# A change to a kernel

A Trainium2 kernel in raw Bass. Each change is traced through the code before it is run; then its result is given, and at the end why.

## The inputs

From the reference program:

~~~python
D_MODEL = 1024
BATCH = 1
SEQ = 256
DEPTH = 2
A_HEADS = 4
A_KEY_DIM = 128
A_VAL_DIM = 128
A_KEY_WIDTH = A_HEADS * A_KEY_DIM
A_WIDTH = A_HEADS * A_VAL_DIM
HGRN_CHUNK = 64
B_WIDTH = D_MODEL - A_WIDTH
B_BLOCKS = 8
B_BLOCK_DIM = B_WIDTH // B_BLOCKS
B_CONV = 4
RG_C = 8.0
C_HEADS = 16
C_HEAD_DIM = D_MODEL // C_HEADS
Q_BLOCK = 128
D_FF = 2816
FFN_CONV = 3
EPS = 1e-6
N_EVEN = (DEPTH + 1) // 2
N_ODD = DEPTH // 2
EVEN_SIZES = (A_KEY_WIDTH, A_KEY_WIDTH, A_WIDTH, A_WIDTH, B_WIDTH, B_WIDTH)
EVEN_IN = sum(EVEN_SIZES)
ODD_SIZES = (D_MODEL, D_MODEL, D_MODEL, C_HEADS)
ODD_IN = sum(ODD_SIZES)
N_MIXERS = 2
N_EVEN_2 = (DEPTH + 1) // 2
N_ODD_2 = DEPTH // 2
MLA_HEADS = 16
QK_NOPE = 64
QK_ROPE = 32
V_DIM = 64
Q_LORA = 384
KV_LORA = 256
MLA_IN = Q_LORA + KV_LORA + QK_ROPE
ROPE_THETA = 10000.0
NEG_INF = -1e30
S5_GROUP = 16
S5_GROUPS = D_MODEL // S5_GROUP
S5_STATE = 64
DT_MIN = 0.001
DT_MAX = 0.1
N_EXPERTS = 8
TOP_K = 2
D_FF_EXPERT = 3584
def setup_inputs(seed=0):
    out = dict(first_inputs(seed))
    for name, value in second_inputs(seed + 1).items():
        if name != "x":
            out[name + "_2"] = value
    return out
def setup_inputs(seed=0):
    import zlib
    import numpy as np
    out = dict(_drawn_inputs(seed))
    spreads = {}
    factors = {'hgrn_lb_logits': 4.924,
     'rg_ba': 8.0,
     'rg_bx': 8.0,
     'ffn_conv_b': 3.364,
     'mix_norm_2': 2.893,
     'mla_q_norm_2': 8.0,
     'mla_kv_norm_2': 5.224,
     's5_lambda_re_2': 64.0,
     's5_lambda_im_2': 26.824,
     's5_log_dt_2': 39.2,
     's5_b_re_2': 59.384,
     's5_b_im_2': 50.248,
     's5_c_re_2': 29.936,
     's5_c_im_2': 51.24,
     'ffn_norm_2': 3.825}
    for name, (base, spread) in spreads.items():
        noise = np.random.default_rng([zlib.crc32(name.encode()), seed]).standard_normal(out[name].shape)
        drawn = base * np.exp(spread * noise) if base else spread * noise
        out[name] = __import__('jax').numpy.asarray(drawn.astype(out[name].dtype))
    for name, factor in factors.items():
        out[name] = (out[name] * factor).astype(out[name].dtype)
    return out
~~~

## The kernel

This version passes the check below. Parts that the changes do not touch are left out, as marked.

~~~python
from contextlib import ExitStack
import numpy as np
import concourse.bass as bass
from concourse import mybir
P = 128
T = 256
D = 1024
KD = D // P
HEADS = 16
HD = D // HEADS
ROPE = 32
EPS = 1e-6
NEG = -1e30
A_HEADS = 4
CHUNK = 64
# ... lines 16 to 19 left out
FF_TILES = FF // P
EXPERTS = 8
FE = 3584
FE_TILES = FE // P
# ... lines 24 to 26 left out
SLOTS = 4
SLOT = 6144
UNIT_TILES = 6
# ... lines 30 to 36 stand in the diff
FT_UNIT = 2
STRIP = 64
F32 = mybir.dt.float32
# ... lines 40 to 43 left out
TURN_B = float(np.float32(np.floor((2 * np.pi - TURN_A) * 2.0**21) / 2.0**21))
# ... lines 45 to 79 left out
FT0, _t = {}, 0
for _name, _c in FFN.items():
    FT0[_name] = _t
    _t += _c
NORMS = [("n1", 8), ("n2", 8), ("n3", 8), ("n4", 8), ("n5", 8), ("n6", 8), ("n7", 8),
# ... lines 85 to 114 left out
CST = {}
# ... lines 116 to 127 left out
    def wait(self, n=None):
        self.eng.wait_ge(self.sem, self.n if n is None else n)
def build_program(nc, a):
    ctx = ExitStack()
    with ctx:
# ... lines 133 to 157 left out
        col = sb("col", [P, 32])
        crowded = sb("crowded", [P, 1], mybir.dt.int32)
        pos_i = sb("pos_i", [1, T], mybir.dt.int32)
        rows_in = nc.dram_tensor("rows_in", (EXPERTS * T, D), F32, kind="Internal").ap()
        rows_out = nc.dram_tensor("rows_out", ((EXPERTS + 2) * CAP, D), F32, kind="Internal").ap()
        ident = cst[:, CST["ident"]:CST["ident"] + P]
        mask = cst[:, CST["mask"]:CST["mask"] + P]
# ... lines 165 to 167 left out
        before = cst[:, CST["before"]:CST["before"] + P]
        pair_row = cst[:, CST["pair"]:CST["pair"] + PAIRS]
        iota8 = cst[:, CST["iota8"]:CST["iota8"] + 8]
        def v(name, i, n=1):
            return vec[:, VEC[name] + i:VEC[name] + i + n]
        def part(start, tiles=1):
            return scr[:, start * T:(start + tiles) * T]
        ps = ctx.enter_context(nc.psum_tensor("ps", [P, 8, 512], F32))
# ... lines 176 to 192 left out
            return tok[:, n // 2, n % 2 * 512:n % 2 * 512 + 512]
        def y_sum(d):
# ... lines 195 to 200 stand in the diff
        lead_act, lead_dve = sem("lead_act"), sem("lead_dve")
        s5_loaded = sem("s5_loaded")
# ... lines 203 to 217 left out
        up_ready = sem("up_ready")
# ... lines 219 to 223 left out
        hid_ready = sem("hid_ready")
# ... lines 225 to 233 left out
        at = {n: sem("at_" + n) for n in (
            "flog", "maskmade", "biased", "fscaled", "rcol", "rcoltaken", "fbias", "logsig", "c", "vtile", "vtaken", "scores", "max", "exp", "prob",
            "pturned", "eventaken", "oddtaken", "out", "reduced", "trig", "turned", "roped")}
# ... lines 237 to 241 left out
        fin = {n: sem("fin_" + n) for n in ("tokens", "root", "row", "rowtaken", "ytaken", "yeready")}
        out_taken = sem("out_taken")
        combined, first_copied = sem("combined"), sem("first_copied")
        moe_up_loaded = [sem(f"moe_up_loaded{i}") for i in range(RING)]
        moe_down_loaded = [sem(f"moe_down_loaded{i}") for i in range(RING)]
        moe_free = sem("moe_free")
        mo = {n: sem("mo_" + n) for n in (
            "sel", "pos", "posm", "flag", "hturned", "htaken", "pick", "gathered", "xready", "place",
            "yetaken", "yturned", "yeready", "spread", "weighted", "pturned", "rows",
            "scattered", "loaded", "ystored", "returned")}
# ... lines 252 to 261 left out
        gbuf, vbuf, hid = ([part(4 * k + i) for i in range(4)] for k in range(3))
        gnorm, vnorm = ([part(24 + 2 * k + i) for i in range(2)] for k in range(2))
        UNITS = FF_TILES // FT_UNIT
# ... lines 265 to 298 left out
        tmp = part(30, 2).rearrange("p (a n) -> p a n", a=2)
        pbuf, pTs = ([scr[:, (at_ + 3 * i) * P:(at_ + 3 * i + 3) * P] for i in range(4)]
                     for at_ in (2 * 26, 2 * 32))
        halves = [part(i, 2).rearrange("p (a n) -> p a n", a=4)
                  for i in (*range(0, 12, 2), *range(20, 34, 2))]
        sv = halves[0]
# ... lines 305 to 313 stand in the diff
        posm = part(24)[:, 0:2 * 8].rearrange("p (g n) -> p g n", g=2)
        sel = part(25)[:, 0:2 * 8].rearrange("p (g n) -> p g n", g=2)
        mixd = [part(32)[:, 0:P], part(32)[:, P:2 * P]]
        s5p = part(34, 3).rearrange("p (a n) -> p a n", a=24)
        k0T = part(37).rearrange("p (q n) -> p q n", q=KD)
        abar = mixT[:].rearrange("p a n -> p (a n)").rearrange("p (r t c) -> p r t c", r=2, t=S5_TILES)
        aT = proj[:, 8:16].rearrange("p a n -> p (a n)").rearrange("p (r q n) -> p r q n", r=2, q=KD)
        caT = part(12, 8).rearrange("p (r q n) -> p r q n", r=2, q=KD)
# ... lines 322 to 331 left out
        scale_of = {"fox": 1.0, "mla": float(np.float32((HD + ROPE) ** -0.5))}
# ... lines 333 to 335 left out
        ring_slots = [(len(LOADED) - SLOTS + k) % SLOTS for k in range(2)]
        ups = [slots[ring_slots[h // 3]][:, h % 3 * UP:(h % 3 + 1) * UP] for h in range(RING)]
# ... lines 338 to 344 stand in the diff
        no_rows = mixT[0:CAP, 0:4].rearrange("p a n -> p (a n)")
        block = ctx.enter_context(nc.Block())
        @block.sync
        def _(sp):
            for g in range(2):
                sp.dma_start(xin[:, g], a["x"][g]).then_inc(x_loaded[g], 16)
            sp.dma_start(cst[:, :], a["cst"]).then_inc(small_loaded, 16)
            sp.dma_start(vec[:, :], a["vec"]).then_inc(small_loaded, 16)
            first = UNIT_TILES // 2 * KD * P
            sp.wait_ge(slot_free, 1)
            sp.dma_start(slots[0][:, 0:first], a["w_even_in"][0, :, 0:first]).then_inc(first_loaded, 16)
            sp.dma_start(slots[0][:, first:], a["w_even_in"][0, :, first:]).then_inc(slot_loaded[0], 16)
            for name in STREAM:
                sizes, u0, w = phase_units(name), UNIT0[name], a["w_" + name]
                def load(u, unit, name=name, sizes=sizes, w=w, u0=u0):
                    sp.wait_ge(slot_free, unit + u0 + 1)
                    sp.dma_start(slots[(u0 + u) % SLOTS][:, 0:sizes[u]],
                                 w[bass.ds(unit, 1), :, 0:sizes[u]].rearrange("o p n -> p (o n)")
                                 ).then_inc(slot_loaded[(u0 + u) % SLOTS], 16)
# ... lines 364 to 368 left out
                for u in range(fours * SLOTS, len(sizes)):
                    if name == "even_in" and u == 0:
                        continue
                    load(u, u)
                    if name == "ffn2" and u == SLOTS - 1:
                        sp.wait_ge(x_ready, 6 * KD)
                        sp.dma_start(cT, a["s5_cT"]).then_inc(s5_loaded, 16)
                        sp.dma_start(bexp, a["s5_b"]).then_inc(s5_loaded, 16)
                    if name == "even_in" and u == 1:
                        for dst, small in ((rgw[:, :, :, :], "rgw"), (wf[:, :, :], "wf"),
# ... lines 379 to 390 stand in the diff
                                                      if n % SLOTS == s) + 1)
                load_up(h, h)
            for h in range(RING):
                load_down(h, h)
            last = EXPERTS * FE_TILES // RING - 1
            sp.wait_ge(up_ready, 2 * FT0["moe"] + 2)
            load_up(0, RING)
            with sp.Fori(1, last) as i:
                for h in range(RING):
                    sp.wait_ge(up_ready, i * (2 * RING) + (2 * (FT0["moe"] + h - RING) + 4))
                    load_up((h + 1) % RING, i * RING + (h + 1))
                    sp.wait_ge(moe_free, i * RING + h + 1)
                    load_down(h, i * RING + h)
            for h in range(RING):
                if h + 1 < RING:
                    sp.wait_ge(up_ready, 2 * (FT0["moe"] + (last - 1) * RING + h) + 4)
                    load_up(h + 1, last * RING + h + 1)
                sp.wait_ge(moe_free, last * RING + h + 1)
                load_down(h, last * RING + h)
            for g in range(2):
                sp.wait_ge(out_taken, 2 * (g + 1))
                sp.dma_start(a["out"][g], proj[:, 0:8].rearrange("p a n -> p (a n)")[
                    :, g * D:(g + 1) * D]).then_inc(out_stored, 16)
            sp.wait_ge(out_stored, 32)
        @block.gpsimd
        def _(pool):
# ... lines 417 to 421 left out
            for e in range(EXPERTS):
                pool.dma_start(rows_in[e * T:e * T + CAP, :], no_rows).then_inc(mo["scattered"], 16)
            for e in range(EXPERTS - 1, EXPERTS + 2):
                pool.dma_start(rows_out[e * CAP:(e + 1) * CAP, :], no_rows
# ... lines 426 to 430 left out
            pool.wait_ge(mix_ready, KD)
            for b in (0, 2):
# ... lines 433 to 441 stand in the diff
                pool.indirect_dma_start(
# ... lines 443 to 456 stand in the diff
                    out=returned[:, n], out_offset=None, in_=rows_out,
                    in_offset=bass.IndirectOffsetOnAxis(ap=back_row[:, n:n + 1], axis=0)
# ... lines 459 to 461 left out
        def _(act):
# ... lines 463 to 467 left out
            def root(name):
# ... lines 469 to 472 left out
                act.activation(rms[:, :], sum_of(name), ACT.Sqrt, bias=EPS,
                               scale=1.0 / (P * dict(NORMS)[name])).then_inc(rms_ready, 1)
# ... lines 475 to 506 left out
            def hgrn_rglru():
# ... lines 508 to 563 left out
                for b in range(2):
                    act.wait_ge(hg["total"], b + 1)
                    act.activation(rr[:, b * 512:(b + 1) * 512], ps[:, 4 + b, :], ACT.Sqrt, bias=EPS,
                                   scale=1.0 / P).then_inc(hg["root"], 1)
# ... lines 568 to 630 left out
            def feed_forward(phase, conv):
                layer = {"ffn0": 0, "ffn1": 1}.get(phase, 0)
                def hidden(j, f, i):
# ... lines 634 to 653 left out
                    act.activation(vbuf[j % 4], vnorm[j % 2], ACT.Identity, bias=bias_v,
                                   scale=tap_v).then_inc(val_init, 1)
# ... lines 656 to 663 left out
            def dense_seven(phase, conv):
                layer = {"ffn0": 0, "ffn1": 1}.get(phase, 0)
                def start(src, dst, half, u, done):
                    for j in range(2):
                        f = 2 * u + j
                        act.activation(dst[:, j], src[:, j], ACT.Identity,
                                       bias=v("ffn_conv_b", (layer * 2 + half) * FF_TILES + f),
                                       scale=v("ffn_conv_w", ((layer * 3 + 2) * 2 + half) * FF_TILES + f)
# ... lines 672 to 729 left out
            def s5_mixer():
                pre_norm("m2")
                def steps(q):
                    if q:
                        act.wait_ge(s5["phase"], q)
                    for j in range(4):
                        act.activation(sv[:, j], pair_row, ACT.Copy,
                                       scale=s5p[:, PHI2, 4 * q + j:4 * q + j + 1]
                                       ).then_inc(s5["steps"], 1)
                def sincos(q):
# ... lines 740 to 744 left out
                    act.activation(scs[q % 2], scs[q % 2], ACT.Sin, scale=-TWO_PI_SAFE,
                                   bias=float(np.pi / 2)).then_inc(s5["sincos"], 1)
# ... lines 747 to 772 left out
                for q in range(KD):
                    act.wait_ge(s5["ysum"], q + 1)
# ... lines 775 to 781 left out
            def take_tokens(half):
# ... lines 783 to 792 left out
                if half:
                    for g in range(2):
                        act.activation(col[:, g:g + 1], col[:, 24 + g:25 + g], ACT.Sqrt,
                                       bias=col[:, 26 + g:27 + g], scale=1.0 / D).then_inc(rt["root"], 1)
                for g in range(2):
                    act.activation(vtok[:, g, half * 512:half * 512 + 512], ps[:, g, :], ACT.Copy
                                   ).then_inc(mo["htaken"], 1)
            def experts_gathered():
# ... lines 801 to 808 stand in the diff
                with act.If(act.value_load(crowded[0:1, 0:1], min_val=0, max_val=1) == 1):
                    for b in range(4):
# ... lines 811 to 813 left out
                    for b in range(4):
                        act.wait_ge(rt["hturned"], b + 1)
                        for c in (2 * b, 2 * b + 1):
                            act.activation(hT[:, c], ps[:, 4 + b, c % 2 * T:c % 2 * T + T], ACT.Copy,
                                           scale=v("ffn_norm", 8 + c)).then_inc(rt["taken"], 1)
                    feed_forward("moe", False)
                    act.activation(stat[:, 0, 0:1], ones[:, 0:1], ACT.Sqrt)
                with act.Else():
                    experts_gathered()
                    act.activation(stat[:, 0, 0:1], ones[:, 0:1], ACT.Sqrt)
                    act.wait_ge(moe_free, RING + EXPERTS * FE_TILES)
                    act.activation(ysum[:, 5:8], ps[:, 1, 0:3 * CAP].rearrange("p (a n) -> p a n", a=3),
                                   ACT.Copy).then_inc(fin["ytaken"], 1)
                    act.wait_ge(mo["yturned"], 2 * EXPERTS)
                    act.wait_ge(mo["ystored"], 16 * (EXPERTS - 1))
                    act.activation(ye[:, 512:1024], ps[0:CAP, 3, :], ACT.Copy
                                   ).then_inc(fin["yeready"], 1)
            def router():
                act.activation(stat[:, 0, 0:1], ones[:, 0:1], ACT.Sqrt)
                take_tokens(1)
                for b in range(2):
                    act.wait_ge(fin["row"], b + 1)
                    act.activation(gain_row[:, b * 512:(b + 1) * 512], ps[:, 6 + b, :], ACT.Copy
                                   ).then_inc(fin["rowtaken"], 1)
# ... lines 838 to 840 left out
            def final_norm():
                for g in range(2):
                    for half in range(2):
                        n = 2 * g + half
                        act.wait_ge(fin["tokens"], n + 1)
# ... lines 846 to 853 left out
                    act.activation(col[:, 4 + g:5 + g], col[:, 25 + 2 * g:26 + 2 * g], ACT.Sqrt,
                                   bias=col[:, 28 + g:29 + g], scale=1.0 / D).then_inc(fin["root"], 1)
            act.wait_ge(cleared, 1)
            own.mark(act.activation(stat[:, 0, 0:1], ones[:, 0:1], ACT.Sqrt))
            for g in range(2):
# ... lines 859 to 862 left out
                act.activation(col[:, g:g + 1], col[:, 24 + g:25 + g], ACT.Sqrt, bias=EPS,
                               scale=1.0 / D).then_inc(lead_act, 1)
# ... lines 865 to 894 left out
        def _(pe):
# ... lines 896 to 940 left out
            def feed_forward(phase):
                n_ft = FFN[phase]
                def up(f, i):
                    u, half = f // FT_UNIT, f % FT_UNIT
                    n = UNIT0[phase] + u
                    w = slots[n % SLOTS]
                    if half == 0:
                        pe.wait_ge(slot_loaded[n % SLOTS], LOADED[n] + i * 16)
                    for k in range(2):
                        for c in range(KD):
                            o = ((k * FT_UNIT + half) * KD + c) * P
                            m = pe.matmul(pair(f, k), w[:, o:o + P], hT[:, c], start=c == 0,
                                          stop=c == KD - 1, skip_group_check=True)
                        m.then_inc(up_ready, 1)
                def down(f, i, first=False, last=False):
                    u, half = f // FT_UNIT, f % FT_UNIT
                    w = slots[(UNIT0[phase] + u) % SLOTS]
                    pe.wait_ge(hid_ready, i * 8 + (FT0[phase] + f + 1))
                    for d in range(KD):
                        o = (2 * FT_UNIT * KD + half * KD + d) * P
                        m = pe.matmul(acc(d), w[:, o:o + P], hid[f % 4], start=first and d % 2 == 0,
                                      stop=last, skip_group_check=True)
                        if last:
                            m.then_inc(acc_ready, 1)
                    if half == FT_UNIT - 1 and not last:
                        m.then_inc(slot_free, 1)
# ... lines 967 to 991 left out
            def dense_seven(phase):
                def four(k, n, weights, x, first):
                    for c in range(4):
                        m = pe.matmul(product(k, n), weights[:, c * P:(c + 1) * P], x[:, c],
                                      start=first and c == 0, stop=c == 3, skip_group_check=True)
                    return m
# ... lines 998 to 1009 left out
                def up(u, k):
                    pe.wait_ge(up_scaled, SCALED0[phase] + 2 * (u - 1) + k + 1)
                    plain(u, k)
                    summed(u, k)
                def down(u, half):
                    w = slots[(UNIT0[phase] + u) % SLOTS]
                    pe.wait_ge(hid_ready, HID0[phase] + 2 * u + 2)
                    last = u == UNITS - 1 and half == 1
                    for d in range(KD):
                        o = (2 * FT_UNIT * KD + half * KD + d) * P
                        m = pe.matmul(acc(d), w[:, o:o + P], hid2[u % 2][:, half],
                                      start=u == half == 0 and d % 2 == 0, stop=last,
                                      skip_group_check=True)
                        if last:
                            m.then_inc(acc_ready, 1)
                    if half and not last:
                        m.then_inc(slot_free, 1)
# ... lines 1027 to 1293 left out
            def s5_mixer():
# ... lines 1295 to 1297 left out
                def inputs(q):
# ... lines 1299 to 1426 left out
            def up_weights(f, rounds):
                pe.wait_ge(moe_up_loaded[f % RING], rounds * 16 + 16 * (f // RING + 1))
                return ups[f % RING]
            def down_weights(f, rounds):
                pe.wait_ge(moe_down_loaded[f % RING], rounds * 16 + 16 * (f // RING + 1))
                return downs[f % RING]
            def experts_dense():
                pe.sem_inc(mo["gathered"], 2 * EXPERTS)
# ... lines 1435 to 1455 left out
                with pe.Fori(0, EXPERTS) as e:
                    def up(f):
                        w = up_weights(f, e * (FE_TILES // RING))
                        for k in range(2):
                            for c in range(KD):
                                o = (k * KD + c) * P
                                m = pe.matmul(pair(f, k), w[:, o:o + P], hT[:, c], start=c == 0,
                                              stop=c == KD - 1, skip_group_check=True)
                            m.then_inc(up_ready, 1)
                    def down(f):
                        w = down_weights(f, e * (FE_TILES // RING))
                        pe.wait_ge(hid_ready, e * FE_TILES + (FT0["moe"] + f + 1))
                        for d in range(KD):
                            m = pe.matmul(acc(d), w[:, d * P:(d + 1) * P], hid[f % 4],
                                          start=False, stop=False, skip_group_check=True)
                        m.then_inc(moe_free, 1)
                    up(0)
                    for f in range(FE_TILES):
                        if f + 1 < FE_TILES:
                            up(f + 1)
                        down(f)
                pe.wait_ge(moe_free, RING + EXPERTS * FE_TILES)
                pe.sem_inc(acc_ready, KD)
                pe.wait_ge(x_ready, X_VERSION["mf"] * KD)
                for c in range(KD):
                    for g in range(2):
                        m = pe.transpose(out_chunk(g, c), xT[:, c, g * P:(g + 1) * P], ident)
# ... lines 1483 to 1526 stand in the diff
                def spread(n, bank):
# ... lines 1528 to 1577 stand in the diff
                    spread(n, 4 + n)
            def experts():
                pe.sem_inc(moe_free, RING)
                pe.wait_ge(mo["flag"], 1)
                pe.wait_ge(mo["posm"], 2)
                pe.wait_ge(mo["htaken"], 4)
                pe.wait_ge(fin["rowtaken"], 2)
# ... lines 1585 to 1588 left out
            pe.sem_inc(slot_free, SLOTS)
# ... lines 1590 to 1625 left out
        def _(dve):
# ... lines 1627 to 1668 left out
            def hgrn_rglru():
# ... lines 1670 to 1716 left out
                for c in (1, 2):
                    dve.wait_ge(hg["upd"], c + 1)
                    dve.wait_ge(hg["state"], 4 * c - 3)
                    for h in range(A_HEADS):
                        n, last = c * 512 + h * P, h * T + c * CHUNK + CHUNK - 1
# ... lines 1722 to 1906 left out
            def dense_seven(phase, conv):
# ... lines 1908 to 1925 left out
                def convolve(u, half, src, dst):
                    count, first = 3 * HID0[phase] + 6 * u, half * 2 + 1
# ... lines 1928 to 2074 left out
            def s5_mixer():
# ... lines 2076 to 2133 left out
                dve.tensor_tensor(wr[:, :, :], wr[:, :, :], v("ffn_norm", 8, KD).rearrange(
                    "p (c o) -> p c o", o=1).to_broadcast([P, KD, EXPERTS]), ALU.mult
                    ).then_inc(rt["weights"], 1)
                dve.wait_ge(rt["weights"], 1)
# ... lines 2138 to 2141 left out
            def skip(q):
                dve.wait_ge(s5["y"], q + 1)
                dve.scalar_tensor_tensor(out=sq[:, q], in0=proj[:, q], scalar=v("s5_d", q),
                                         in1=ps[:, q % 2, 0:T], op0=ALU.mult, op1=ALU.add
                                         ).then_inc(s5["ysum"], 1)
            def router():
# ... lines 2148 to 2150 left out
                dve.tensor_copy(col[:, 8:24], ps[:, 2, 0:16]).then_inc(rt["sums"], 1)
# ... lines 2152 to 2176 left out
                own.mark(dve.scalar_tensor_tensor(
                    out=posm[:].rearrange("p g n -> p (g n)"), in0=ps[:, 3, 0:16], scalar=1.0,
                    in1=sel[:].rearrange("p g n -> p (g n)"), op0=ALU.add, op1=ALU.mult))
                own.wait()
                dve.tensor_scalar(crowded[:, :], tiny[:, LMAX, 0:1], float(CAP), None, ALU.is_gt
                                  ).then_inc(mo["flag"], 1)
# ... lines 2183 to 2188 stand in the diff
                step(dve.tensor_tensor(tiny[:, GA, 0:2], tiny[:, GA, 0:2], tiny[:, GB, 0:2],
                                       ALU.mult))
                for g in range(2):
# ... lines 2192 to 2214 left out
                        op0=ALU.mult, op1=ALU.add))
                own.wait()
                dve.tensor_copy(idx[:, 0, :], where[:, 5, :]).then_inc(mo["rows"], 1)
# ... lines 2218 to 2224 stand in the diff
                    dve.wait_ge(fin["root"], g + 1)
                    step(dve.reciprocal(col[:, 6 + g:7 + g], col[:, 4 + g:5 + g]))
                    for half in range(2):
                        dve.scalar_tensor_tensor(
                            out=tokens(2 * g + half), in0=tokens(2 * g + half),
                            scalar=col[:, 6 + g:7 + g], in1=gain_row[:, half * 512:(half + 1) * 512],
# ... lines 2231 to 2244 stand in the diff
                                          tiny[:, CB0 + g, e:e + 1], ALU.is_equal, ALU.mult
# ... lines 2246 to 2255 stand in the diff
                        dve.tensor_copy(ysum[:, d:d + n], ps[:, d // 5, 0:n * CAP].rearrange(
                            "p (a n) -> p a n", a=n)).then_inc(mo["yetaken"], 1)
                def take_turned(e):
                    if e:
# ... lines 2260 to 2266 stand in the diff
                    return dve.tensor_tensor(tokens(n), tokens(n), ps[:, bank, :], ALU.add)
                def add_returned(n):
                    g, k = divmod(n, 2)
# ... lines 2270 to 2296 stand in the diff
                    add(n, 4 + n).then_inc(fin["tokens"], 1)
            def experts():
                with dve.If(dve.value_load(crowded[0:1, 0:1], min_val=0, max_val=1) == 1):
                    dve.sem_inc(mo["rows"], 2)
                    dve.sem_inc(mo["yeready"], 2 * EXPERTS)
                    for g in range(2):
                        dve.tensor_scalar(mixd[g], ident, col[:, 2 + g:3 + g], None, ALU.mult
# ... lines 2304 to 2308 left out
                    for n in range(4):
                        dve.tensor_copy(tokens(n), ps[:, 2 * (n % 2) + n // 2, :]
                                        ).then_inc(fin["tokens"], 1)
# ... lines 2312 to 2382 left out
    out, at = np.zeros((len(sizes), P, max(sizes)), w.dtype), 0
# ... lines 2384 to 2396 left out
def layouts(i):
# ... lines 2398 to 2408 left out
    for l in range(2):
        up = i["ffn_w_up"][l]
# ... lines 2411 to 2417 left out
    f["w_mla_uq"] = linear_units(np.concatenate(
        [w[:, :, :HD].reshape(Q_LORA, -1), w[:, :, HD:].reshape(Q_LORA, -1)], 1),
        phase_units("mla_uq"))
    w = i["mla_w_ukv_2"][0].reshape(KV_LORA, HEADS, 2 * HD)
    f["w_mla_uk"] = linear_units(w[:, :, :HD].reshape(KV_LORA, D), phase_units("mla_uk"))
    f["w_mla_uv"] = w[:, :, HD:].reshape(2, P, D).transpose(1, 0, 2).reshape(1, P, -1)
    f["w_mla_o"] = linear_units(i["mla_w_o_2"][0], phase_units("mla_o"))
# ... lines 2425 to 2435 stand in the diff
        for h in range(2):
            blocks[k, :, h, :, h, :] = i[name][0].reshape(RG_TILES, 2, 64, 64)[:, h]
    f["rgw"] = blocks.reshape(2, RG_TILES, P, P).transpose(2, 0, 1, 3)
    f["positions"] = i["positions_2"].reshape(1, T)
    b = np.zeros((2, 2, 64, S5_TILES, 2, 16), np.float32)
    c = np.zeros((2, 2, 64, KD, 4, 2, 16), np.float32)
# ... lines 2442 to 2491 left out
~~~

## The check

Each version is built for the chip and then run in the instruction-level simulator with its race detector on. The run must end, and the outputs must be finite and agree with the reference within bounds. A version can fail by a data race, a semaphore race, a deadlock, NaN or inf, wrong values, a read of memory that it has not written, or a refusal by the build. The simulator fills memory that was never written with NaN and refuses most reads of bytes that still belong to an earlier tile.

## Change 1, to the kernel above

~~~diff
--- before.py
+++ after.py
@@ -30,7 +30,8 @@
 WORK = 4
 UP, DOWN = 2 * D, D
 RING = 4
-SPREAD_AT, PLACE_AT, GATHER_AT, SINGLE = 1, 5, 6, 7
+GROUPS = FE_TILES // RING
+WEIGHTED_AT = 16
 RETURN_AT = 16
 ZEROED = 16 * (EXPERTS + 3)
 CAP = 96
@@ -195,6 +196,8 @@
             return ps[:, d // 5, d % 5 * CAP:d % 5 * CAP + CAP]
         def pair(f, k):
             return ps[:, 4 + f % 2 * 2 + k, 0:T]
+        def gate_up(f, k):
+            return ps[:, 4 + f % 2, k * CAP:(k + 1) * CAP]
         small_loaded, late_loaded = sem("small_loaded"), sem("late_loaded")
         x_loaded = [sem(f"x_loaded{g}") for g in range(2)]
         first_loaded = sem("first_loaded")
@@ -305,9 +308,9 @@
         ss, scs, sA, sB, sC, sD = (halves[1 + 2 * i:3 + 2 * i] for i in range(6))
         tok = proj[:, 0:8].rearrange("p a n -> p (a n)").rearrange("p (g d) -> p g d", g=2)
         gain_row = yT[:, 0:4].rearrange("p a n -> p (a n)")
-        xg = [part(i, 3).rearrange("p (a n) -> p a n", a=KD) for i in (12, 29)]
+        xg = part(12, 3).rearrange("p (a n) -> p a n", a=KD)
+        first_picks = [part(i)[:, 0:2 * CAP].rearrange("p (g n) -> p g n", g=2) for i in (22, 23)]
         ye = part(18, 4)[0:CAP]
-        pick = part(22)[:, 0:2 * CAP].rearrange("p (g n) -> p g n", g=2)
         weighted = part(17)[:, 0:2 * CAP].rearrange("p (g n) -> p g n", g=2)
         place = part(23)[0:CAP]
         ysum = part(26, 3).rearrange("p (a n) -> p a n", a=KD)
@@ -338,7 +341,7 @@
         downs = [slots[ring_slots[1]][:, UP + h * DOWN:UP + (h + 1) * DOWN] for h in range(RING)]
         lone = [slots[(len(LOADED) - SLOTS + k) % SLOTS] for k in (2, 3)]
         hrow = lone[0][:, 0:2 * D].rearrange("p (g d) -> p g d", g=2)
-        xl = [lone[0][0:CAP, 2 * D + i * D:3 * D + i * D] for i in range(2)]
+        xl = lone[0][0:CAP, 2 * D:3 * D]
         returned = lone[1][:, 0:4 * D].rearrange("p (n d) -> p n d", n=4)
         where = part(25)[:, 16:64].rearrange("p (n c) -> p n c", c=8)
         slot_row, back_row = idx[:, 0, 0:4], idx[:, 0, 4:8]
@@ -379,12 +382,11 @@
                                            (wr[:, :, :], "wr"), (pos_i[:, :], "positions")):
                             sp.dma_start(dst, a[small]).then_inc(late_loaded, 16)
             def load_up(h, unit):
-                sp.dma_start(ups[h].rearrange("p (a n) -> p a n", a=2),
-                             a["w_moe"][bass.ds(unit, 1), 0:2].rearrange("o a p n -> p (o a) n")
-                             ).then_inc(moe_up_loaded[h], 16)
+                sp.dma_start(ups[h], a["w_moe"][bass.ds(unit, 1), :, 0:UP].rearrange(
+                                 "o p n -> p (o n)")).then_inc(moe_up_loaded[h], 16)
             def load_down(h, unit):
-                sp.dma_start(downs[h], a["w_moe"][bass.ds(unit, 1), 2:3].rearrange(
-                                 "o a p n -> p (o a n)")).then_inc(moe_down_loaded[h], 16)
+                sp.dma_start(downs[h], a["w_moe"][bass.ds(unit, 1), :, UP:UP + DOWN].rearrange(
+                                 "o p n -> p (o n)")).then_inc(moe_down_loaded[h], 16)
             for h in range(RING):
                 for s in ring_slots[0:1 if h < 3 else 2]:
                     sp.wait_ge(slot_free, SLOTS + max(n for n in range(len(LOADED))
@@ -433,9 +435,9 @@
                 pool.tensor_copy(mask3[:, b * P:(b + 1) * P], mask).then_inc(at["maskmade"], 1)
             pool.memset(mask3[:, P:2 * P], 0.0).then_inc(at["maskmade"], 1)
             def load(e):
-                if e > 1:
-                    pool.wait_ge(mo["loaded"], 16 * (e - 1))
-                pool.dma_start(xl[e % 2], rows_in[e * T:e * T + CAP, :]).then_inc(mo["loaded"], 16)
+                if e > 2:
+                    pool.wait_ge(mo["loaded"], 16 * (e - 2))
+                pool.dma_start(xl, rows_in[e * T:e * T + CAP, :]).then_inc(mo["loaded"], 16)
             pool.wait_ge(mo["scattered"], ZEROED)
             pool.wait_ge(mo["rows"], 3)
             for n in range(4):
@@ -443,14 +445,13 @@
                     out=rows_in, out_offset=bass.IndirectOffsetOnAxis(ap=slot_row[:, n:n + 1], axis=0),
                     in_=hrow[:, n // 2], in_offset=None).then_inc(mo["scattered"], 16)
             pool.wait_ge(mo["scattered"], ZEROED + 16 * 4)
-            load(1)
             load(2)
             for e in range(EXPERTS - 1):
+                if e + 3 < EXPERTS:
+                    pool.wait_ge(mo["gathered"], 2 * (e + 3))
+                    load(e + 3)
                 pool.wait_ge(mo["yeready"], 2 * e + 2)
                 pool.dma_start(rows_out[e * CAP:(e + 1) * CAP, :], ye).then_inc(mo["ystored"], 16)
-                if e + 3 < EXPERTS:
-                    pool.wait_ge(mo["gathered"], 2 * (e + 2))
-                    load(e + 3)
             pool.wait_ge(mo["ystored"], 16 * (EXPERTS - 1))
             for n in range(4):
                 pool.indirect_dma_start(
@@ -801,8 +802,8 @@
                 with act.Fori(0, EXPERTS * FE_TILES // 4) as i:
                     for j in range(4):
                         n = i * 4 + (FT0["moe"] + j)
-                        act.wait_ge(up_ready, 2 * n + 1)
-                        act.activation(gbuf[j][:, 0:CAP], pair(j, 0)[:, 0:CAP], ACT.Silu
+                        act.wait_ge(up_ready, 2 * n + 2)
+                        act.activation(gbuf[j][:, 0:CAP], gate_up(j, 0), ACT.Silu
                                        ).then_inc(gate_act, 1)
             def experts():
                 act.wait_ge(mo["flag"], 1)
@@ -1483,44 +1484,37 @@
                     if c % 4 == 3:
                         m.then_inc(out_turned, 1)
             def experts_gathered():
-                def gather(e, bank0):
+                def gather(e):
                     pe.wait_ge(mo["pick"], 2 * e + 2)
                     for b in range(2):
                         for k in range(4):
                             c = 4 * b + k
                             for g in range(2):
                                 for s in range(0, P, STRIP):
-                                    m = pe.matmul(ps[s:s + STRIP, bank0 + b, k * CAP:(k + 1) * CAP],
+                                    m = pe.matmul(ps[s:s + STRIP, 2 * e + b, k * CAP:(k + 1) * CAP],
                                                   vtok[:, g, c * P + s:c * P + s + STRIP],
-                                                  pick[:, g], start=g == 0, stop=g == 1,
+                                                  first_picks[e][:, g], start=g == 0, stop=g == 1,
                                                   skip_group_check=True)
                         m.then_inc(mo["gathered"], 1)
-                def turn_rows(e, bank0):
-                    pe.wait_ge(mo["loaded"], 16 * e)
-                    pe.wait_ge(mo["yeready"], 2 * (e - 1))
+                def turn_rows(loads):
+                    pe.wait_ge(mo["loaded"], loads)
                     for b in range(2):
                         for k in range(4):
                             for s in range(0, P, STRIP):
                                 o = (4 * b + k) * P + s
-                                m = pe.matmul(ps[s:s + STRIP, bank0 + b, k * CAP:(k + 1) * CAP],
-                                              xl[e % 2][:, o:o + STRIP], ident[0:CAP, 0:CAP],
+                                m = pe.matmul(ps[s:s + STRIP, 2 + b, k * CAP:(k + 1) * CAP],
+                                              xl[:, o:o + STRIP], ident[0:CAP, 0:CAP],
                                               start=True, stop=True, skip_group_check=True)
                         m.then_inc(mo["gathered"], 1)
-                def turn_sums(e):
-                    if e < EXPERTS - 1:
-                        pe.wait_ge(mo["yetaken"], 2 * e + 2)
-                    else:
-                        pe.wait_ge(mo["place"], 1)
-                        pe.wait_ge(mo["yetaken"], 2 * e + 1)
-                        pe.wait_ge(fin["ytaken"], 1)
+                def turn_sums(copies, bank0=6):
+                    pe.wait_ge(mo["yetaken"], copies)
                     for d in range(KD):
-                        m = pe.transpose(ps[0:CAP, 2 + d // 4, d % 4 * P:d % 4 * P + P], ysum[:, d],
-                                         ident)
+                        m = pe.transpose(ps[0:CAP, bank0 + d // 4, d % 4 * P:d % 4 * P + P],
+                                         ysum[:, d], ident)
                         if d % 4 == 3:
                             m.then_inc(mo["yturned"], 1)
-                def turn_place(e):
+                def turn_place():
                     pe.wait_ge(mo["weighted"], 2)
-                    pe.wait_ge(mo["yeready"], 2 * e)
                     for g in range(2):
                         m = pe.transpose(ps[0:CAP, 2, g * P:(g + 1) * P], weighted[:, g], ident)
                     m.then_inc(mo["pturned"], 1)
@@ -1528,50 +1522,64 @@
                     pe.matmul(ps[:, bank, :], place[:, n // 2 * P:n // 2 * P + P],
                               ye[:, n % 2 * 512:n % 2 * 512 + 512], start=True, stop=True,
                               skip_group_check=True).then_inc(mo["spread"], 1)
-                def up(e, f, i=0):
-                    w = up_weights(f, i + e * (FE_TILES // RING))
+                def up(j, loads, inputs=None):
+                    pe.wait_ge(moe_up_loaded[j], loads)
                     for k in range(2):
                         for c in range(KD):
-                            if f == k == 0:
-                                pe.wait_ge(mo["xready"], e * KD + c + 1)
+                            if inputs is not None and k == 0 and c % 4 == 0:
+                                pe.wait_ge(mo["xready"], inputs + c // 4)
                             for s in range(0, P, STRIP):
                                 o = (k * KD + c) * P + s
-                                m = pe.matmul(pair(f, k)[s:s + STRIP, 0:CAP],
-                                              w[:, o:o + STRIP], xg[e % 2][:, c], start=c == 0,
+                                m = pe.matmul(gate_up(j, k)[s:s + STRIP],
+                                              ups[j][:, o:o + STRIP], xg[:, c], start=c == 0,
                                               stop=c == KD - 1, skip_group_check=True)
                         m.then_inc(up_ready, 1)
-                def down(e, f, i=0):
-                    w = down_weights(f, i + e * (FE_TILES // RING))
-                    pe.wait_ge(hid_ready, i * RING + (e * FE_TILES + FT0["moe"] + f + 1))
-                    if f == 0 and e:
-                        pe.wait_ge(mo["yetaken"], 2 * e)
+                def down(j, loads, hids):
+                    pe.wait_ge(moe_down_loaded[j], loads)
+                    pe.wait_ge(hid_ready, hids)
                     for d in range(KD):
                         for s in range(0, P, STRIP):
                             o = d * P + s
-                            m = pe.matmul(y_sum(d)[s:s + STRIP], w[:, o:o + STRIP],
-                                          hid[f % 4][:, 0:CAP], start=f == 0 and d % 5 == 0,
-                                          stop=f == FE_TILES - 1, skip_group_check=True)
+                            m = pe.matmul(y_sum(d)[s:s + STRIP], downs[j][:, o:o + STRIP],
+                                          hid[j][:, 0:CAP], start=False, stop=False,
+                                          skip_group_check=True)
                     m.then_inc(moe_free, 1)
-                gather(0, 2)
-                up(0, 0)
-                for e in range(EXPERTS):
-                    for f in range(SINGLE):
-                        up(e, f + 1)
-                        if e and f == SPREAD_AT - 1:
-                            turn_sums(e - 1)
-                        if f == PLACE_AT and e == EXPERTS - 1:
-                            turn_place(e)
-                        if f == GATHER_AT and e + 1 < EXPERTS:
-                            turn_rows(e + 1, 2)
-                        down(e, f)
-                    with pe.Fori(0, (FE_TILES - 1 - SINGLE) // RING) as i:
-                        for f in range(SINGLE, SINGLE + RING):
-                            up(e, f + 1, i)
-                            down(e, f, i)
-                    if e + 1 < EXPERTS:
-                        up(e + 1, 0)
-                    down(e, FE_TILES - 1)
-                turn_sums(EXPERTS - 1)
+                def four(e, i, last=False):
+                    def at(scale, plus):
+                        return e * (GROUPS * scale) + i * scale + plus
+                    for j in range(RING):
+                        if j < RING - 1:
+                            up(j + 1, at(16, 16))
+                        elif not last:
+                            up(0, at(16, 32), at(2, 3))
+                        down(j, at(16, 16), at(RING, FT0["moe"] + j + 1))
+                def open_sums(copies):
+                    if copies is not None:
+                        pe.wait_ge(mo["yetaken"], copies)
+                    for b in range(2):
+                        pe.matmul(ps[:, b, 0:1], ident, mask[:, 0:1], start=True, stop=False,
+                                  skip_group_check=True)
+                gather(0)
+                gather(1)
+                up(0, 16, 1)
+                open_sums(None)
+                with pe.Fori(0, EXPERTS - 2) as e:
+                    with pe.Fori(0, GROUPS) as i:
+                        four(e, i)
+                    turn_rows(e * 16 + 16)
+                    open_sums(e * 2 + 2)
+                    turn_sums(e * 2 + 2)
+                with pe.Fori(0, GROUPS) as i:
+                    four(EXPERTS - 2, i)
+                turn_place()
+                open_sums(2 * (EXPERTS - 2) + 2)
+                turn_sums(2 * (EXPERTS - 2) + 2)
+                with pe.Fori(0, GROUPS - 1) as i:
+                    four(EXPERTS - 1, i)
+                four(EXPERTS - 1, GROUPS - 1, True)
+                pe.wait_ge(mo["place"], 1)
+                pe.wait_ge(fin["ytaken"], 1)
+                turn_sums(2 * (EXPERTS - 1) + 1, 2)
                 pe.wait_ge(mo["yeready"], 2 * EXPERTS - 1)
                 pe.wait_ge(fin["yeready"], 1)
                 for n in range(4):
@@ -2183,6 +2191,7 @@
                 dve.tensor_scalar(posm[:], posm[:], -1.0, None, ALU.add).then_inc(mo["posm"], 2)
                 dve.wait_ge(mo["posm"], 2)
                 picks(0)
+                picks(1)
                 dve.wait_ge(rt["exp"], 1)
                 step(dve.tensor_scalar(tiny[:, GB, 0:2], tiny[:, GA, 0:2], 1.0, None, ALU.add))
                 step(dve.reciprocal(tiny[:, GB, 0:2], tiny[:, GB, 0:2]))
@@ -2218,7 +2227,7 @@
             def picks(e):
                 count = cst[:, CST["time"] + T // 2:CST["time"] + T // 2 + CAP]
                 for g in range(2):
-                    dve.tensor_scalar(pick[:, g], count, posm[:, g, e:e + 1], col[:, 2 + g:3 + g],
+                    dve.tensor_scalar(first_picks[e][:, g], count, posm[:, g, e:e + 1], col[:, 2 + g:3 + g],
                                       ALU.is_equal, ALU.mult).then_inc(mo["pick"], 1)
             def final_norm():
                 for g in range(2):
@@ -2231,14 +2240,15 @@
                             op0=ALU.mult, op1=ALU.mult).then_inc(out_taken, 1)
             def experts_gathered():
                 count = cst[:, CST["time"] + T // 2:CST["time"] + T // 2 + CAP]
-                def take_input(e, bank0):
+                def take_input(e):
                     for b in range(2):
                         dve.wait_ge(mo["gathered"], 2 * e + b + 1)
-                        for k in range(4):
-                            dve.tensor_scalar(xg[e % 2][:, 4 * b + k],
-                                              ps[:, bank0 + b, k * CAP:(k + 1) * CAP],
-                                              v("ffn_norm", 8 + 4 * b + k), None, ALU.mult
-                                              ).then_inc(mo["xready"], 1)
+                        dve.tensor_tensor(
+                            xg[:, 4 * b:4 * b + 4],
+                            ps[:, (2 if e else 0) + b, 0:4 * CAP].rearrange("p (c n) -> p c n", c=4),
+                            v("ffn_norm", 8 + 4 * b, 4).rearrange("p (c o) -> p c o", o=1
+                                                                  ).to_broadcast([P, 4, CAP]),
+                            ALU.mult).then_inc(mo["xready"], 1)
                 def weights(e):
                     for g in range(2):
                         dve.tensor_scalar(weighted[:, g], count, posm[:, g, e:e + 1],
@@ -2246,10 +2256,9 @@
                                           ).then_inc(mo["weighted"], 1)
                 def hidden(e, f):
                     n = e * FE_TILES + FT0["moe"] + f
-                    dve.wait_ge(up_ready, 2 * n + 2)
                     dve.wait_ge(gate_act, n + 1)
                     dve.tensor_tensor(hid[f % 4][:, 0:CAP], gbuf[f % 4][:, 0:CAP],
-                                      pair(f, 1)[:, 0:CAP], ALU.mult).then_inc(hid_ready, 1)
+                                      gate_up(f, 1), ALU.mult).then_inc(hid_ready, 1)
                 def take_sums(e):
                     dve.wait_ge(moe_free, RING + (e + 1) * FE_TILES)
                     for d, n in ((0, 5), (5, 3))[0:1 if e == EXPERTS - 1 else 2]:
@@ -2260,7 +2269,8 @@
                         dve.wait_ge(mo["ystored"], 16 * e)
                     for b in range(1 if e == EXPERTS - 1 else 2):
                         dve.wait_ge(mo["yturned"], 2 * e + b + 1)
-                        dve.tensor_copy(ye[:, b * 512:(b + 1) * 512], ps[0:CAP, 2 + b, :]
+                        dve.tensor_copy(ye[:, b * 512:(b + 1) * 512],
+                                        ps[0:CAP, (2 if e == EXPERTS - 1 else 6) + b, :]
                                         ).then_inc(mo["yeready"], 1)
                 def add(n, bank):
                     dve.wait_ge(mo["spread"], n + 1)
@@ -2270,27 +2280,30 @@
                     step(dve.scalar_tensor_tensor(
                         out=tok[:, g], in0=returned[:, n], scalar=tiny[:, (GB, GA)[k], g:g + 1],
                         in1=tok[:, g] if k else vtok[:, g], op0=ALU.mult, op1=ALU.add))
-                take_input(0, 2)
+                take_input(0)
                 dve.wait_ge(mo["htaken"], 4)
                 for g in range(2):
                     dve.tensor_scalar(hrow[:, g], vtok[:, g], col[:, 2 + g:3 + g], None, ALU.mult
                                       ).then_inc(mo["rows"], 1)
                 for e in range(EXPERTS):
                     for f in range(FE_TILES):
+                        if f % RING == 0 and f < FE_TILES - RING:
+                            dve.sem_inc(mo["xready"], 2)
+                        if f == FE_TILES - 1 and e < EXPERTS - 1:
+                            dve.wait_ge(up_ready, 2 * (e * FE_TILES + FT0["moe"] + f) + 2)
+                            take_input(e + 1)
                         hidden(e, f)
-                        if e and f == SPREAD_AT - 1:
+                        if e and f == 0:
                             take_turned(e - 1)
+                        if e == EXPERTS - 2 and f == WEIGHTED_AT:
+                            weights(e + 1)
+                        if e == EXPERTS - 1 and f == 1:
+                            dve.wait_ge(mo["pturned"], 1)
+                            dve.tensor_copy(place, ps[0:CAP, 2, 0:T]).then_inc(mo["place"], 1)
                         if e == EXPERTS - 1 and RETURN_AT <= f < RETURN_AT + 4:
                             if f == RETURN_AT:
                                 dve.wait_ge(mo["returned"], 16 * 4)
                             add_returned(f - RETURN_AT)
-                        if f == PLACE_AT - 2 and e == EXPERTS - 1:
-                            weights(e)
-                        if f == PLACE_AT and e == EXPERTS - 1:
-                            dve.wait_ge(mo["pturned"], 1)
-                            dve.tensor_copy(place, ps[0:CAP, 2, 0:T]).then_inc(mo["place"], 1)
-                        if f == GATHER_AT and e + 1 < EXPERTS:
-                            take_input(e + 1, 2)
                     take_sums(e)
                 take_turned(EXPERTS - 1)
                 for n in range(4):
@@ -2425,11 +2438,11 @@
     f["w_s5_in"] = linear_units(i["s5_w_in_2"][0], phase_units("s5_in"))
     w = i["s5_w_glu_2"][0].reshape(D, 2, KD, P).transpose(0, 2, 1, 3).reshape(D, 2 * D)
     f["w_s5_glu"] = linear_units(w, phase_units("s5_glu"))
-    w = np.empty((EXPERTS, FE_TILES, 3, P, KD, P), np.float32)
+    w = np.empty((EXPERTS, FE_TILES, P, 3, KD, P), np.float32)
     for k, name in enumerate(("moe_w_gate_2", "moe_w_up_2")):
-        w[:, :, k] = i[name][0].reshape(EXPERTS, KD, P, FE_TILES, P).transpose(0, 3, 2, 1, 4)
-    w[:, :, 2] = i["moe_w_down_2"][0].reshape(EXPERTS, FE_TILES, P, KD, P)
-    f["w_moe"] = w.reshape(EXPERTS * FE_TILES, 3, P, KD * P)
+        w[:, :, :, k] = i[name][0].reshape(EXPERTS, KD, P, FE_TILES, P).transpose(0, 3, 2, 1, 4)
+    w[:, :, :, 2] = i["moe_w_down_2"][0].reshape(EXPERTS, FE_TILES, P, KD, P)
+    f["w_moe"] = w.reshape(EXPERTS * FE_TILES, P, UP + DOWN)
     f["wr"] = i["moe_w_router_2"][0].reshape(KD, P, EXPERTS).transpose(1, 0, 2)
     blocks = np.zeros((2, RG_TILES, 2, 64, 2, 64), np.float32)
     for k, name in enumerate(("rg_wa", "rg_wx")):
~~~

### Trace

1. Hunks in order.
   - Constants: the old positions go; `GROUPS` = 28/4 = 7 and `WEIGHTED_AT = 16` arrive.
   - `gate_up(f, k)`: bank 4 + f%2, columns k·96.
   - `xg` is single (parts 12–14), `first_picks` takes parts 22 and 23, and `xl` is single.
   - `load_up`/`load_down` read the new `w_moe` layout.
   - Pool: `load(1)` is gone, and `load(e + 3)` waits on `mo["gathered"]` ahead of the store.
   - ACT waits `up_ready` 2n+2.
   - PE: `gather(0)` uses banks 0–1, `gather(1)` and `turn_rows` banks 2–3, `turn_sums` banks 6–7 (2–3 at the end). `open_sums` touches banks 0–1, and `four` runs inside Fori loops.
   - DVE: `picks(1)`, a two-instruction `take_input`, and `sem_inc(mo["xready"], 2)`. The weights and place steps move.
   - Host: `w_moe` becomes [EXPERTS·FE_TILES, P, 3072].

2. Weights. `w` is [E, F, P, 3, KD, P], so partition p holds gate, up and down runs of 1024 each. `ups[j]` at `(k * KD + c) * P` reads gate or up chunk c. `downs[j]` at d·P reads the down run. Both slices have the widths of their destinations, 2048 and 1024. The layout agrees.

3. Buffers. `xg` holds 8·96 = 768 = 3·256 elements. `first_picks[1]` shares part 23 with `place`, which is written only at e=7, f=1, after `pturned`. PE finished `gather(1)` long before that. `ye` covers parts 18–21, so nothing overlaps there.

4. Load counts in `four`. With G = 7e+i, `at(16, 16)` is 16(G+1), the round needed by slots 1..3 and by the downs. `up(0, at(16, 32))` asks for round G+2, which is the next group. `hid_ready` is 28e+4i+FT0+j+1. At e=7, i=6, j=3 that is FT0+224, the final count.

5. Gate and up in one bank. The `start` at k=1 clears bits over columns of k=0, but that group has already finished. The Trainium skill on PSUM says only bits clear, so the gate data stays. Strips 0 and 64 lie in different quadrants. Would PE write the bank while ACT or DVE reads it? The order is up(j+1), down(j), up(j+2), and down(j) waits `hid_ready` for j. DVE reads after `gate_act`, so ACT and DVE are also apart.

6. `open_sums`. The matmul with `start=True` on column 0 clears the bits of all four quadrants of bank b and writes mask column 0. Every later down has `start=False`, so column 0 adds to that value, and the rest overwrite at the first down and add from then on. Is mask column 0 zero? The defining line is left out. The additive mask is copied to blocks 0 and 2 with 0.0 between them, and the probabilities are turned afterwards. That indicates rows of queries, whose key 0 is always visible, hence 0.

7. Reopening. Loop trip e waits `yetaken` 2e+2, both `take_sums(e)` copies. After expert 6 the value is 14. At the end, 15 plus `fin["ytaken"]` covers the DVE copy of bank 0 and the ACT copy of bank 1. `turn_sums` into banks 6–7 follows `take_turned(e-1)`, because that copy precedes `take_sums(e)` on DVE's FIFO.

8. Pool. `load(2)` gives loaded 16, and PE trip 0 waits 16. Trip 5 waits 96, the sixth load, for expert 7. Each later load waits `gathered` 2(e+3), after `turn_rows` for expert e+2, so the single `xl` is free. Could the earlier wait block a store? At e=4 it needs 14, supplied by PE trip 4, which needs `yetaken` only from expert 3. DVE's `take_turned(3)` needs `ystored` 48, from Pool trips 0–2. No cycle forms.

9. Inputs to later experts. `take_input(e+1)` at f=27 waits for all ups of expert e, so single `xg` is free. It needs `gathered` 3, 4 at e=0, and 5, 6 at e=1 from PE trip 0. `turn_rows` then overwrites banks 2–3 only after PE's `xready` wait has seen those copies. `turn_place` into bank 2 after expert 6 has the same protection.

10. `xready` totals. `take_input(0)` gives 2. Sem_incs at f=0,4,...,20 give 12, reaching 14. `take_input(1)` reaches 16. PE asks 2G+3 and 2G+4: 4 at G=0, 14 at G=5, 16 at G=6. The totals match, so no `xready` wait asks for more than is added.

11. Which increment meets which wait? A middle boundary first. The sem_inc at e=1, f=0 follows `take_sums(0)`, which waits `moe_free` 32. That needs the last down, issued after PE's wait for 16. So it cannot stand in for `take_input(1)`.

12. Now the first boundary. DVE issues two `tensor_tensor` instructions, each with `.then_inc(mo["xready"], 1)`. It then waits `htaken` 4, which is already met, and issues two `hrow` instructions. At e=0, f=0 it runs `dve.sem_inc(mo["xready"], 2)`. No wait on `xready`, `rows` or anything derived from the `xg` writes lies between. PE's `up(0, 16, 1)` waits for 1 and then 2.

13. Does DVE's FIFO close this? The Trainium skill's PSUM page separates engine instructions, which signal at completion, from semaphore operations run by the sequencer. The latter wait only for dispatch of prior work. With a queue eight deep, the sem_inc can fire while the `take_input(0)` writes are in flight, and then it alone satisfies both PE waits. PE could read `xg` early, and `open_sums(None)` could write bank 0 or 1 while DVE reads it. The later waits on `gate_act` come after the increment. In the dense branch, by contrast, `pe.sem_inc(acc_ready, KD)` follows a wait on `moe_free`.

14. Remaining places. `weights(7)` at e=6, f=16 precedes PE's `weighted` wait after expert 6. Place is copied at f=1 of expert 7, before `mo["place"]` is asked for. Spread banks 4–7 are free by then.

15. Weighing. Counts, banks and layouts hold. The one open place is the first `sem_inc` on `xready`: two kinds of increment, mutually unordered, can both meet PE's waits for 1 and 2. The forecast is a semaphore race there, with the `xg` data race as its consequence. The doubt is whether the checker orders a same-engine sem_inc behind earlier completions.

Verdict before the run: it fails with a semaphore race (chance of passing: 42 in 100).

### Result

The version failed with a semaphore race.

~~~text
SemaphoreRace: PE (I-7053) waits for semaphore $241 mo_xready >= 1, which can be met by DVE (I-12504) (incremented it to 1) and also by DVE (I-12510) (incremented it to 4): on hardware the wait may pass after either.
~~~

## Trying a fix

Steps 12 and 13 found this fault. I-7053 is PE's first xready wait in `up(0, 16, 1)`. I-12504 is likely the first `take_input(0)` instruction, and I-12510, which reaches 4, the first `dve.sem_inc`. The repair must order that increment after both input completions.

~~~diff
--- before.py
+++ after.py
@@ -2282,4 +2282,5 @@
                         in1=tok[:, g] if k else vtok[:, g], op0=ALU.mult, op1=ALU.add))
                 take_input(0)
+                dve.wait_ge(mo["xready"], 2)
                 dve.wait_ge(mo["htaken"], 4)
                 for g in range(2):
~~~

DVE now sees xready 2, which only `take_input(0)` can supply, before its first sem_inc. Every later increment follows the two that PE's waits for 1 and 2 count. Totals stay the same, and the wait depends only on `gather(0)`, so no cycle forms. At later boundaries `take_sums` already waits for `moe_free`. The remaining risk is a hidden second fault, such as the left-out contents of mask column 0 in `open_sums`. Chance of passing: 86 in 100.

The patched version passed the check.

The pass confirms the missing order: the patch cures the fault (not run on a chip) and keeps the whole change. The wait also holds back the two `hrow` instructions, which do not need it; a wait directly before the first `sem_inc` would give the same order without that. The forecast's doubt about mask column 0, whose definition is left out, did not show as a failure. The printed lines show no other place to mend.

## Why change 1 failed

The Trainium skill's PSUM page supplies the deciding rule: an engine instruction signals at completion, while a semaphore operation on the sequencer waits only for dispatch of earlier work. By that rule a chip could be harmed too (not run). In the printed lines, the kernel before change 1 raised `xready` from engine instructions in `take_input`, with no `sem_inc` on it.

The trace in hindsight. The forecast of a semaphore race was right, and steps 12 and 13 decided it. The recount of step 10 holds: 2, then 14 after six increments, then 16. Step 11 also holds: `take_sums(0)` waits for 4 + 28 = 32, which comes after PE's wait for 16. Step 6 rested on the left-out definition of the mask's column 0, for which it inferred 0; the patched version's pass agrees with that. The result settles the doubt in step 15: the checker does not order a `sem_inc` behind earlier engine completions on the same queue. The added wait in the patched version also removes the overlap on `xg` and on banks 0 and 1 named in step 13.

To carry over. When a change adds a `sem_inc` to a semaphore that engine instructions on the same queue also raise, check it against each wait on that semaphore that does not count it. It is safe if it is ordered after that wait, as in step 11, or after the completion of the increments that the wait counts, as in the patch. Queue order alone gives only dispatch of the engine instructions, not their completion.
